# A change to a kernel

A Trainium2 kernel in raw Bass. Each change is traced through the code before it is run; then its result is given, and at the end why.

## The inputs

From the reference program:

~~~python
D_MODEL = 1024
BATCH = 1
SEQ = 256
DEPTH = 2
BLOCK = 128
MLA_HEADS = 8
MLA_NOPE = 64
MLA_ROPE = 32
MLA_V = 64
MLA_Q_RANK = 256
MLA_KV_RANK = 128
ROPE_BASE = 10000.0
CONV_CH = 256
CONV_GROUPS = 4
CONV_WIDTH = 31
SWA_HEADS = 4
SWA_KV_HEADS = 2
SWA_HEAD_DIM = 64
WINDOW = 128
MLA_OUT = MLA_HEADS * MLA_V
SWA_OUT = SWA_HEADS * SWA_HEAD_DIM
D_MIX = MLA_OUT + CONV_CH + SWA_OUT
IN_SPLITS = (MLA_Q_RANK, MLA_KV_RANK, MLA_ROPE, 2 * CONV_CH,
             SWA_HEADS * SWA_HEAD_DIM, SWA_KV_HEADS * SWA_HEAD_DIM, SWA_KV_HEADS * SWA_HEAD_DIM)
D_IN = 256 + 128 + 32 + 512 + 256 + 128 + 128
N_SUBKEYS = 128
N_EXPERTS = N_SUBKEYS * N_SUBKEYS
PEER_HEADS = 8
PEER_QDIM = 256
PEER_TOPK = 16
DN_ALPHA = (2 * DEPTH) ** 0.25
DN_BETA = (8 * DEPTH) ** -0.25
EPS = 1e-6
ADA_SCALE = 0.1
kernel_name = "hybrid_mla_conformer_swa_peer_deepnorm"
_drawn_inputs = setup_inputs
def setup_inputs(seed: int = 0) -> dict:
    key = jax.random.key(seed)
    ks = jax.random.split(key, 32)
    f32 = jnp.float32
    L, D = DEPTH, D_MODEL
    def nrm(k, shape, scale):
        return jax.random.normal(k, shape, f32) * scale
    def gain(k, shape):
        return 1.0 + 0.02 * jax.random.normal(k, shape, f32)
    return {
        "x": nrm(ks[0], (BATCH, SEQ, D), 1.0),
        "c": nrm(ks[1], (BATCH, D), 1.0),
        "w_ada": nrm(ks[2], (L, D, 6 * D), ADA_SCALE * D ** -0.5),
        "b_ada": nrm(ks[3], (L, 6 * D), 0.02),
        "w_in": nrm(ks[4], (L, D, D_IN), D ** -0.5),
        "g_q": gain(ks[5], (L, MLA_Q_RANK)),
        "w_uq": nrm(ks[6], (L, MLA_Q_RANK, MLA_HEADS * (MLA_NOPE + MLA_ROPE)), MLA_Q_RANK ** -0.5),
        "g_kv": gain(ks[7], (L, MLA_KV_RANK)),
        "w_ukv": nrm(ks[8], (L, MLA_KV_RANK, MLA_HEADS * (MLA_NOPE + MLA_V)), MLA_KV_RANK ** -0.5),
        "w_dw": nrm(ks[9], (L, CONV_WIDTH, CONV_CH), CONV_WIDTH ** -0.5),
        "b_dw": nrm(ks[10], (L, CONV_CH), 0.02),
        "g_conv": gain(ks[11], (L, CONV_CH)),
        "b_conv": nrm(ks[12], (L, CONV_CH), 0.02),
        "w_pw": nrm(ks[13], (L, CONV_CH, CONV_CH), CONV_CH ** -0.5),
        "b_pw": nrm(ks[14], (L, CONV_CH), 0.02),
        "sinks": nrm(ks[15], (L, SWA_HEADS), 1.0),
        "w_o": nrm(ks[16], (L, D_MIX, D), DN_BETA * D_MIX ** -0.5),
        "g_ln1": gain(ks[17], (L, D)),
        "b_ln1": nrm(ks[18], (L, D), 0.02),
        "w_pq": nrm(ks[19], (L, D, PEER_HEADS * PEER_QDIM), D ** -0.5),
        "sub_keys": nrm(ks[20], (L, PEER_HEADS, 2, N_SUBKEYS, PEER_QDIM // 2), (PEER_QDIM // 2) ** -0.5),
        "u_tab": nrm(ks[21], (L, N_EXPERTS, D), D ** -0.5),
        "v_tab": nrm(ks[22], (L, N_EXPERTS, D), DN_BETA),
        "g_ln2": gain(ks[23], (L, D)),
        "b_ln2": nrm(ks[24], (L, D), 0.02),
    }
def setup_inputs(seed=0):
    import zlib
    import numpy as np
    out = dict(_drawn_inputs(seed))
    spreads = {}
    factors = {'g_q': 4.278, 'g_kv': 3.329, 'g_conv': 2.699, 'b_conv': 3.123, 'sinks': 5.752}
    for name, (base, spread) in spreads.items():
        noise = np.random.default_rng([zlib.crc32(name.encode()), seed]).standard_normal(out[name].shape)
        drawn = base * np.exp(spread * noise) if base else spread * noise
        out[name] = __import__('jax').numpy.asarray(drawn.astype(out[name].dtype))
    for name, factor in factors.items():
        out[name] = (out[name] * factor).astype(out[name].dtype)
    return out
~~~

## The kernel

This version passes the check below. Parts that the changes do not touch are left out, as marked.

~~~python
import concourse.bass as bass
from concourse import mybir
from concourse.alu_op_type import AluOpType as ALU
from contextlib import ExitStack
F32 = mybir.dt.float32
U32 = mybir.dt.uint32
ACT = mybir.ActivationFunctionType
AX = mybir.AxisListType
P = 128
LAYERS = 2
D = 1024
SEQ = 256
TB = SEQ // P
KC = D // P
Q_RANK, KV_RANK, ROPE, CONV, TAPS = 256, 128, 32, 256, 31
MH, NOPE, MV = 8, 64, 64
# ... lines 17 to 25 left out
PH, PK, TOPK, NSUB = 8, 128, 16, 128
# ... lines 27 to 36 left out
NCAND = sum(na * nb for _, na, nb in RECTS)
TOKS = P // TOPK
RUNS = P // TOKS
QUAD = 32
PER_QUAD = QUAD // TOKS
# ... lines 42 to 45 left out
C_SIN = C_COS + TB * ROPE // 2
C_IOTA = C_SIN + TB * ROPE // 2
C_ONES = C_IOTA + NCAND
C_LOW = C_ONES + P
C_HIGH = C_LOW + TOKS
C_COLUMN = C_HIGH + RUNS
C_PICKROW = C_COLUMN + PER_QUAD * QUAD
C_END = C_PICKROW + 1
Z_IDX, Z_COEF = 0, RUNS
# ... lines 55 to 61 stand in the diff
ADA_CHUNKS = 6 * D // ADA_N
# ... lines 63 to 68 stand in the diff
LAST_SLOT = TURNS * TOPK
def head_of(g):
    o = g % PH
    return o if g // PH % TB == 0 else PH - 1 - o
def wpq_loads():
    held, user, loads = {}, {}, []
    for g in range(TURNS):
        what = (g // (PH * TB), head_of(g))
        b = what[1] % 2
        if held.get(b) != what:
            loads.append((g, what[0], what[1], user.get(b)))
            held[b] = what
        user[b] = g
    return loads
def wpq_count(g):
    b = head_of(g) % 2
# ... lines 85 to 91 stand in the diff
BACK_X = {0: 118, 1: 82, 2: 82, 3: 82}
def gate_slot(m):
    return (m + 1) * PH * TOPK - (1 if m < BLOCKS - 1 else 20)
def bank_uses():
    uses = []
    def use(slot, *names):
        uses.extend((slot, name) for name in names)
    for l in range(LAYERS):
        for c in range(ADA_CHUNKS):
            use(ada_slot(l, c), ("ad", l, c))
            use(ada_slot(l, c) + 1.25, ("as", l, c))
    for m in range(BLOCKS):
        l, t = divmod(m, TB)
        b = BASE[m]
        for rel, names in ((5, "xa"), (6, "xb"), (8, "p0 p1 p2"), (24, "ra rb" if l else ""), (25, "sq sk"),
                           (27, "cn"), (28, "glu" if t else "glu wd"), (30, "q0 q1"), (31, "kv0 kv1"),
                           (36, "hq0 hq1"), (37, "hk0 hk1"), (39, "s0 s1 s2"), (41, "s3 s4 s5" if t else ""),
                           (46, "pt0 pt1 pt2"), (48, "pt3 pt4 pt5" if t else ""), (51, "o0 o1"),
                           (53, "ot0 ot1"), (56, "cr"), (58, "pw"), (59, "g0 g1"), (61, "w0 w1"), (79, "na nb"),
                           (SK_SLOT.get(m, 0), "" if t else "sk0 sk1 sk2 sk3"),
# ... lines 112 to 114 left out
    return [name for _, name in sorted(uses, key=lambda u: u[0])]
def in_slot_order(*jobs):
    ahead = [[next(job), n, job] for n, job in enumerate(jobs)]
    def upto(slot):
        while ahead:
            first = min(ahead, key=lambda a: (a[0], a[1]))
            if first[0] > slot:
                break
            try:
                first[0] = next(first[2])
            except StopIteration:
                ahead.remove(first)
    return upto
# ... lines 128 to 136 left out
def build(nc, x, c, w_ada, b_ada, w_in, g_q, w_uq, g_kv, w_ukv, w_dw, b_dw, g_conv, b_conv, w_pw,
          b_pw, sinks, w_o, g_ln1, b_ln1, w_pq, sub_keys, u_tab, v_tab, g_ln2, b_ln2, consts, out):
    ctx = ExitStack()
    with ctx:
        def sb(name, shape, dt=F32):
            return ctx.enter_context(nc.sbuf_tensor(name, shape, dt))
        cst = sb("cst", [P, C_END])
        ring = sb("ring", [P, UR + VR, D])
        xs = sb("xs", [P, TB, D])
        h = sb("h", [P, TB, D])
# ... lines 147 to 153 stand in the diff
        vrows = sb("vrows", [P, TB, MH, MV])
        vs = sb("vs", [P, TB, SKV * SD])
        ksT = sb("ksT", [P, SKV, SEQ])
        rows3 = sb("rows3", [P, AH * 2 * P])
        hc = sb("hc", [P, CC, PAD + P])
        rowbuf = sb("rowbuf", [P, ADA_N])
        cdiag = sb("cdiag", [P, DIAGS, P])
        modc = sb("modc", [P, LAYERS, COLS_B])
        colT = sb("colT", [P, LAYERS * (COLS_B + 4 * KC)])
        lift = sb("lift", [P, KC])
        ccol = sb("ccol", [P, KC])
        cpad = sb("cpad", [P, 2, P])
# ... lines 166 to 203 left out
        place = sb("place", [P, 2, RUNS, QUAD])
# ... lines 205 to 215 left out
        column_mask = cst[:, C_COLUMN:C_COLUMN + PER_QUAD * QUAD].rearrange("p (s m) -> p s m", s=PER_QUAD)
        def view(t, lo, *shape):
            n = 1
            for d in shape:
                n *= d
            ap = t[:, lo:lo + n]
            if len(shape) == 2:
                return ap.rearrange("p (a b) -> p a b", a=shape[0])
            if len(shape) == 3:
                return ap.rearrange("p (a b c) -> p a b c", a=shape[0], b=shape[1])
            return ap
        def rows(ap, parts, shape):
            return ap[0:parts].rearrange("p (a b) -> p a b", a=shape)
        def over(ap, n):
# ... lines 230 to 236 stand in the diff
        wukv = view(small, 1536, MH * (NOPE + MV))
        wpw = view(small, 2560, CC, CONV)
        raw_b, raw_ln = skT[0:LAYERS * COLS_B, 0, :], skT[0:4 * LAYERS * KC, 1, :]
        pT = view(win, 0, AH, 2, P)
        qrows = view(win, 3072, MH, QK)
        krows = view(win, 3840, MH, QK)
        qTh = view(win, 4608, MH, P)
        qsT = view(win, 5632, SH, P)
        cqT = view(win, 6144, 2, P)
        ckvT = view(win, 6400, P)
        crow = view(win, 6528, CONV)
        hnT = view(win, 6784, CC, P)
        sk_raw = view(win, 0, 2 * PH, PK)
        last_rows = view(win, 0, 2, D)
        S = view(rows3, 0, AH, 2 * P)
        proj = view(rows3, 0, O_VS)
        mixjunk = view(rows3, 1536, 512)
        rT = view(rows3, 2048, KC, P)
# ... lines 255 to 264 stand in the diff
        use_of = {name: u for u, name in enumerate(order)}
        def mcol(l, part, k):
            return modc[:, l, part * KC + k:part * KC + k + 1]
        def ln_cols(which, l):
            lo = LAYERS * COLS_B + (which * LAYERS + l) * KC
            return colT[:, lo:lo + KC]
        def ln_col(which, l, k):
            return ln_cols(which, l)[:, k:k + 1]
        def run_of(k):
            return PER_QUAD * (k % (P // QUAD)) + k // (P // QUAD)
        def conv_step(j):
            return j // CC, j % CC
        XN_ORDER = [(1, 0), (1, 1), (2, 0), (1, 2), (2, 1), (1, 3), (2, 2), (2, 3)]
# ... lines 278 to 284 stand in the diff
        u_used gelu_out coef_ready coef_turned place_ready v_used y_made y_out out_ready out_stored""".split()
        s = {n: ctx.enter_context(nc.semaphore(n)) for n in names}
        u_in = [ctx.enter_context(nc.semaphore(f"u_in{i}")) for i in range(UR)]
        v_in = [ctx.enter_context(nc.semaphore(f"v_in{i}")) for i in range(VR)]
        def full(eng, name):
            eng.wait_ge(s["bank_full"], use_of[name] + 1)
            return SHARED[use_of[name] % 3]
        def out_of(name):
            return s[f"bank_out{use_of[name] % 3}"]
        def taken(eng, name):
            eng.wait_ge(out_of(name), use_of[name] // 3 + 1)
        block = ctx.enter_context(nc.Block())
        u_flat = u_tab.rearrange("l e d -> (l e) d")
        v_flat = v_tab.rearrange("l e d -> (l e) d")
# ... lines 299 to 315 stand in the diff
                sp.dma_start(wukv, w_ukv[l]).then_inc(got, 16)
                sp.dma_start(wpw, w_pw[l].rearrange("(k p) n -> p k n", p=P)).then_inc(got, 16)
                sp.dma_start(wdraw[0:1, :], b_dw[l:l + 1, :]).then_inc(got, 16)
                sp.dma_start(wdraw[1:1 + TAPS, :], w_dw[l]).then_inc(got, 16)
                sp.dma_start(cols[:, 0:2], g_q[l].rearrange("(k p) -> p k", p=P), allow_slow_non_contiguous=True).then_inc(got, 16)
                sp.dma_start(cols[:, 2:3], g_kv[l].rearrange("(k p) -> p k", p=P), allow_slow_non_contiguous=True).then_inc(got, 16)
                for j, w in enumerate((g_conv, b_conv, b_pw)):
                    sp.dma_start(cols[:, 3 + 2 * j:5 + 2 * j], w[l].rearrange("(k p) -> p k", p=P),
                                 allow_slow_non_contiguous=True).then_inc(got, 16)
                sp.dma_start(sinkb[:, :], sinks[l:l + 1, :].to_broadcast([P, SH])).then_inc(got, 16)
            def startup():
                yield BASE[0]
                sp.dma_start(cst[:, :], consts).then_inc(s["consts_in"], 16)
                sp.dma_start(ccol[:, :], c.rearrange("b (k p) -> p (b k)", p=P), allow_slow_non_contiguous=True).then_inc(s["c_in"], 16)
                ada_load(0, 0)
                sp.dma_start(raw_b, b_ada.rearrange("l (j p) -> (l j) p", p=P)).then_inc(s["rows_in"], 16)
                for j, w in enumerate((g_ln1, b_ln1, g_ln2, b_ln2)):
# ... lines 333 to 361 stand in the diff
                for k in range(WIN_SLOTS):
                    win_load(m, k)
                for k in range(WIN_SLOTS, KC):
                    yield BASE[m] + 9 + 2 * (k - WIN_SLOTS)
                    sp.wait_ge(s["win_used"], 3 * m + k - WIN_SLOTS + 1)
                    win_load(m, k)
            def second_layer():
# ... lines 369 to 387 stand in the diff
                    sp.dma_start(last_rows[:, j, :], w[1:2, :].to_broadcast([P, D])).then_inc(s["ln_in"], 16)
            def query_weights():
                for g, l, hd, last in wpq_loads():
                    if last is not None:
                        yield TOPK * (last - 3) + 13
                        sp.wait_ge(s["q_made"], last + 1)
                        wpq_load(l, hd)
            def stores():
                for t in range(TB):
# ... lines 397 to 405 stand in the diff
        def _(pool):
            def gather_u(g, k):
                n = g * TOPK + k
                if k == 0:
                    pool.wait_ge(s["idx_ready"], g + 1)
                if n >= UR:
                    pool.wait_ge(s["u_used"], n - UR + 1)
# ... lines 413 to 416 left out
            def gather_v(g, k):
# ... lines 418 to 420 left out
                if n >= VR:
                    pool.wait_ge(s["v_used"], n - VR + 1)
                nc.gpsimd.indirect_dma_start(
                    out=ring[:, UR + n % VR, :], out_offset=None, in_=v_flat,
                    in_offset=bass.IndirectOffsetOnAxis(ap=vidx[:, g % 2, run_of(k):run_of(k) + 1], axis=0)
                ).then_inc(v_in[n % VR], 16)
            full(pool, ("ad", 0, ADA_CHUNKS - 1))
# ... lines 428 to 434 left out
        def _(act):
# ... lines 436 to 438 left out
            def normalise(to, src, st):
# ... lines 440 to 443 left out
                return f(to, src, ACT.Identity, scale=st[:, 2:3], bias=st[:, 3:4])
            def modulation(l):
                for k in range(ADA_CHUNKS):
                    yield ada_slot(l, k) + 0.75
                    if k:
                        full(act, ("as", l, k - 1))
                    bank = full(act, ("ad", l, k))
                    copy(rowbuf[:, :], bank[:, :]).then_inc(out_of(("ad", l, k)), 1)
            def second_norm(m, b):
                t = m % TB
                last = m == BLOCKS - 1
                if not last:
# ... lines 456 to 458 left out
                    copy(h[:, t, 512:D], Y[1][:, :]).then_inc(s["y_out"], 1)
# ... lines 460 to 466 left out
            def mixing(m, b):
                l, t = divmod(m, TB)
                cut = slice(t * P, (t + 1) * P)
                for half, name in enumerate(("xa", "xb")):
                    yield b + 6 + half
                    act.wait_ge(s["cols_ready"], 4 * l + 1)
                    bank = full(act, (name, m))
                    for k in range(4):
                        kk = 4 * half + k
                        e = f(hT[:, kk, cut], bank[:, k * P:(k + 1) * P], ACT.Identity,
                              scale=mcol(l, SC1, kk), bias=mcol(l, SH1, kk))
                    if l:
                        for k in range(4):
                            kk = 4 * half + k
                            e = f(rT[:, kk, :], bank[:, k * P:(k + 1) * P], ACT.Identity,
                                  scale=ln_col(G_LN2, l - 1, kk), bias=ln_col(B_LN2, l - 1, kk))
# ... lines 483 to 498 left out
                if l:
                    yield b + 24.5
                    for n, name in enumerate(("ra", "rb")):
# ... lines 502 to 507 left out
                for q, (lo, n) in enumerate(((O_CQ, Q_RANK), (O_CKV, KV_RANK))):
# ... lines 509 to 514 left out
                copy(ksT[0:SD, :, cut], rows(bank[:, 0:2 * P], SD, 2)).then_inc(out_of(("sk", m)), 1)
                yield b + 28
                act.wait_ge(s["small_in"], 16 * SMALL_LOADS * (l + 1))
# ... lines 518 to 531 left out
                taken(act, ("wd", TB * l))
# ... lines 533 to 555 left out
                def heads_out(what, to):
                    for n in range(2):
                        bank = full(act, (f"{what}{n}", m))
                        copy(to[0:QK, 4 * n:4 * n + 4, :], rows(bank, QK, 4)).then_inc(out_of((f"{what}{n}", m)), 1)
                for d in range(33, 52):
# ... lines 561 to 564 left out
                    if d == 38:
                        heads_out("hk", kTh[:, :, cut])
# ... lines 567 to 574 left out
                    if d == 47 or (d == 49 and t):
                        for n in range(3) if d == 47 else range(3, 6):
                            bank = full(act, (f"pt{n}", m))
                            if t:
                                to = pT[:, 2 * n:2 * n + 2, :, :].rearrange("p a b c -> p (a b c)")
                                e = copy(to, bank[:, :])
# ... lines 581 to 586 left out
                copy(hT[:, 0:4, cut], rows(bank, P, 4)).then_inc(out_of(("ot0", m)), 1)
                bank = full(act, ("ot1", m))
                copy(hT[:, 6:8, cut], rows(bank[:, 0:2 * P], P, 2)).then_inc(out_of(("ot1", m)), 1)
# ... lines 590 to 599 left out
                bank = full(act, ("pw", m))
                for n in range(CC):
                    e = f(hT[:, 4 + n, cut], bank[:, n * P:(n + 1) * P], ACT.Identity, bias=cols[:, 7 + n:8 + n])
                e.then_inc(out_of(("pw", m)), 1)
# ... lines 604 to 614 left out
                act.wait_ge(s["cols_ready"], 4 * l + 3)
                banks = [full(act, ("na", m)), full(act, ("nb", m))]
                for kk in range(KC):
                    e = f(hT[:, kk, cut], banks[kk // 4][:, kk % 4 * P:(kk % 4 + 1) * P], ACT.Identity,
                          scale=mcol(l, SC2, kk), bias=mcol(l, SH2, kk))
                e.then_inc(s["h2T_out"], 1)
                for kk in range(KC):
                    e = f(rT[:, kk, :], banks[kk // 4][:, kk % 4 * P:(kk % 4 + 1) * P], ACT.Identity,
                          scale=ln_col(G_LN1, l, kk), bias=ln_col(B_LN1, l, kk))
                    if kk % 4 == 3:
                        e.then_inc(out_of(("na" if kk < 4 else "nb", m)), 1)
# ... lines 626 to 629 left out
                for rel, pair, to in sorted(back, key=lambda e: e[0]):
                    yield b + rel
                    for n, name in enumerate(pair):
                        bank = full(act, (name, m))
                        copy(to[:, t, n * 512:(n + 1) * 512], bank[:, :]).then_inc(out_of((name, m)), 1)
# ... lines 635 to 658 left out
            f(ccol[:, :], ccol[:, :], ACT.Silu).then_inc(s["cs_ready"], 1)
# ... lines 660 to 663 left out
            upto = in_slot_order(modulation(0), mixing(0, BASE[0]), mixing(1, BASE[1]), modulation(1),
# ... lines 665 to 682 left out
        def _(dve):
            v = nc.vector
            chain = Chain(dve, s["dve_chain"])
            def statistics(src, n, st, at, done):
                parts = max(1, n // 512)
                for q in range(parts):
                    cut = slice(q * (n // parts), (q + 1) * (n // parts))
# ... lines 690 to 697 left out
            def modulation(l):
# ... lines 699 to 706 left out
                for k in range(ADA_CHUNKS):
# ... lines 708 to 722 left out
                    if k in (3, 5, 9, 11):
                        chain.sync()
                        dve.sem_inc(s["cols_ready"], 1)
            def second_norm(m, b):
# ... lines 727 to 733 left out
                else:
                    dve.wait_ge(s["y_made"], m + 1)
                    for n in range(2):
                        cut = slice(n * 512, (n + 1) * 512)
# ... lines 738 to 753 left out
            def mixing(m, b):
                l, t = divmod(m, TB)
                xt, ht = xs[:, t, :], h[:, t, :]
                half = ROPE // 2
# ... lines 758 to 775 left out
                sin = cst[:, C_SIN + t * half:C_SIN + (t + 1) * half]
                k1 = proj[:, O_KR:O_KR + half]
                k2 = proj[:, O_KR + half:O_KR + ROPE]
                for q, (a_, b_) in enumerate(((k1, cos), (k2, sin), (k1, sin), (k2, cos))):
                    chain(v.tensor_tensor(krot[:, q, :], a_, b_, ALU.mult))
                taken(dve, ("q1", m))
                q1 = qrows[:, :, NOPE:NOPE + half]
                q2 = qrows[:, :, NOPE + half:QK]
                tmp = [rows(mixjunk[:, q * MH * half:(q + 1) * MH * half], P, MH) for q in range(4)]
                for q, (a_, b_) in enumerate(((q1, cos), (q2, sin), (q1, sin), (q2, cos))):
# ... lines 786 to 792 left out
                chain(v.tensor_copy(krows[:, :, NOPE:NOPE + half], over(krot[:, 0, :], MH)))
                v.tensor_copy(krows[:, :, NOPE + half:QK], over(krot[:, 2, :], MH)).then_inc(s["rope_ready"], 1)
# ... lines 795 to 808 left out
                dve.wait_ge(s["small_in"], 16 * SMALL_LOADS * (l + 1))
# ... lines 810 to 827 left out
                bank = full(dve, ("o1", m))
                v.tensor_tensor(rows(ht[:, 512:768], P, SH), rows(bank[:, 0:256], P, SH), each(rinv[:, MH:AH], SD),
                                ALU.mult).then_inc(out_of(("o1", m)), 1)
# ... lines 831 to 840 left out
                for n in range(2):
                    cut = slice(n * 512, (n + 1) * 512)
                    bank = full(dve, (f"w{n}", m))
                    v.scalar_tensor_tensor(ht[:, cut], grow[:, cut], 1.0, bank[:, :], ALU.add, ALU.mult
                                           ).then_inc(out_of((f"w{n}", m)), 1)
                taken(dve, ("w0", m))
                taken(dve, ("w1", m))
# ... lines 848 to 850 left out
                statistics(xt, D, stat, 14, s["ln_stats"])
            def picks(g, part):
# ... lines 853 to 874 left out
                elif part == 3:
                    chain(v.tensor_scalar(topf[:, 0, :], topf[:, 0, :], float(NSUB), float(NEXP * (g // (PH * TB))),
# ... lines 877 to 889 left out
                elif part < 7:
                    lo = (part - 5) * (TOPK // 2)
                    cut = slice(lo, lo + TOPK // 2)
                    chain(v.tensor_tensor(eq, each(posf[:, cut], NCAND), over(iota_row, TOPK // 2), ALU.is_equal))
# ... lines 894 to 896 left out
                    chain(v.tensor_reduce(eidf[:, cut], eq, AX.X, ALU.add))
# ... lines 898 to 903 left out
            def pairs(to, of):
                lo = 0
                for a, na, nb in RECTS:
                    chain(v.tensor_tensor(rows(to[:, lo:lo + na * nb], P, na), each(of[:, 0, a:a + na], nb),
                                          over(of[:, 1, 0:nb], na), ALU.add))
                    lo += na * nb
            def product(g, k):
# ... lines 911 to 914 left out
                v.scalar_tensor_tensor(ring[:, n % UR, :], ring[:, n % UR, :], 1.0, h[:, g // PH % TB, :], ALU.mult,
# ... lines 916 to 932 left out
            def placements(g):
                dve.wait_ge(s["coef_turned"], g + 1)
                for q in range(P // QUAD):
                    lo = q * PER_QUAD
                    e = v.tensor_tensor(place[:, g % 2, lo:lo + PER_QUAD, :], column_mask,
                                        each(Z_BANK[:, Z_COEF + lo:Z_COEF + lo + PER_QUAD], QUAD), ALU.mult)
# ... lines 939 to 941 left out
            chain(v.memset(cpad[:, :, :], 0.0))
            chain.sync()
            for n in range(2):
                v.tensor_copy(cpad[:, n, 0:QUAD], ccol[:, n * (KC - 1):n * (KC - 1) + 1].to_broadcast([P, QUAD])
                              ).then_inc(s["cpad_ready"], 1)
            dve.wait_ge(s["cols_out"], 1)
            upto = in_slot_order(modulation(0), mixing(0, BASE[0]), mixing(1, BASE[1]), modulation(1),
                                 second_norm(0, BASE[2]), mixing(2, BASE[2]), second_norm(1, BASE[3]), mixing(3, BASE[3]),
                                 second_norm(2, (BLOCKS - 1) * P), second_norm(3, LAST_SLOT))
            for i in range(-2, TURNS):
                for k in range(TOPK):
# ... lines 953 to 958 left out
                    upto(i * TOPK + k)
# ... lines 960 to 963 left out
            upto(LAST_SLOT + P)
        @block.tensor
        def _(pe):
            mm = nc.tensor.matmul
# ... lines 968 to 976 left out
            def filled(e):
                e.then_inc(s["bank_full"], 1)
            def spread(l, part, names):
                for n, name in enumerate(names):
                    bank = fill(name)
                    for k in range(4):
                        e = mm(bank[:, k * P:(k + 1) * P], mcol(l, part, 4 * n + k).to_broadcast([P, P]), ident,
                               start=True, stop=True)
                    filled(e)
            def turned(names, src):
                for n, name in enumerate(names):
                    bank = fill(name)
                    for k in range(4):
                        e = tr(bank[:, k * P:(k + 1) * P], src(4 * n + k), ident)
                    filled(e)
            def modulation(l):
# ... lines 993 to 1007 stand in the diff
                    bank = fill(("as", l, k))
                    taken(pe, ("ad", l, k))
                    for q in range(ADA_C):
                        e = mm(bank[:, q:q + 1], rowbuf[:, q * P:(q + 1) * P], pick_rows, start=True, stop=True)
                    filled(e)
            def gate(m):
                l = m // TB
                yield gate_slot(m)
                pe.wait_ge(s["cols_ready"], 4 * l + 4)
                spread(l, GT2, (("l0", m), ("l1", m)))
            def mixing(m, b):
                l, t = divmod(m, TB)
                cut = slice(t * P, (t + 1) * P)
                for half, name in enumerate(("xa", "xb")):
                    yield b + 5 + half
                    if l == 0:
                        pe.wait_ge(s["x_in"], 16)
                    else:
                        pe.wait_ge(s["xn_out"], xn_count(2, m - TB))
                    bank = fill((name, m))
                    for k in range(4):
                        kk = 4 * half + k
                        e = tr(bank[:, k * P:(k + 1) * P], xs[:, t, kk * P:(kk + 1) * P], ident)
                    filled(e)
                for k in range(KC):
# ... lines 1033 to 1035 left out
                    if k == 0:
                        banks = [fill((f"p{n}", m)) for n in range(3)]
                    slot = k % WIN_SLOTS
                    pe.wait_ge(s[f"win_in{slot}"], 16 * (2 * m + k // WIN_SLOTS + 1 if slot < 3 else m + 1))
                    for n in range(3):
                        e = mm(banks[n][:, 0:PROJ_N], hT[:, k, cut], win_w[slot][:, n * PROJ_N:(n + 1) * PROJ_N],
                               start=k == 0, stop=k == KC - 1)
                        if k == KC - 1:
                            filled(e)
                    if k < KC - WIN_SLOTS:
                        e.then_inc(s["win_used"], 1)
                if l:
                    yield b + 24
                    turned((("ra", m), ("rb", m)), lambda kk: rT[:, kk, :])
# ... lines 1050 to 1055 left out
                filled(e)
# ... lines 1057 to 1059 left out
                filled(e)
# ... lines 1061 to 1065 left out
                filled(e)
# ... lines 1067 to 1071 left out
                filled(e)
                pe.wait_ge(s["small_in"], 16 * SMALL_LOADS * (l + 1))
                if t == 0:
# ... lines 1075 to 1077 left out
                    filled(e)
                yield b + 30
                taken(pe, ("cn", m))
                for n in range(2):
                    bank = fill((f"q{n}", m))
                    for k in range(2):
                        e = mm(bank[:, 0:4 * QK], cqT[:, k, :], wuq[:, k, n * 4 * QK:(n + 1) * 4 * QK],
                               start=k == 0, stop=k == 1)
                    filled(e)
                yield b + 31
                for n in range(2):
                    bank = fill((f"kv{n}", m))
                    filled(mm(bank[:, :], ckvT, wukv[:, n * 512:(n + 1) * 512], start=True, stop=True))
                def taps(j0, j1):
                    for j in range(j0, min(j1, CONV_STEPS)):
                        k, n = conv_step(j)
                        q = CONV_STEPS * m + j
                        if j == 0:
# ... lines 1096 to 1098 left out
                            mm(CV_BANK[:, 0:CONV], ones[0:1, :], wdraw[0:1, :], start=True, stop=False)
                        pe.wait_ge(s["diag_ready"], q + 1)
                        mm(CV_BANK[:, n * P:(n + 1) * P], hc[:, n, k:k + P], cdiag[:, q % DIAGS, :],
                           start=False, stop=False).then_inc(s["diag_used"], 1)
                        if j == CONV_STEPS - 1:
                            mm(CV_BANK[:, 0:CONV], zero_row, any_row[:, 0:CONV], start=False, stop=True
                               ).then_inc(s["conv_made"], 1)
                def head_scores(a, to):
# ... lines 1107 to 1109 left out
                    return mm(to, q_, k_, start=True, stop=True)
                for d in range(31, 53):
                    yield b + d
                    if d == 36:
# ... lines 1114 to 1116 left out
                        for n in range(2):
# ... lines 1118 to 1120 left out
                            filled(e)
                    if d == 37:
                        for n in range(2):
# ... lines 1124 to 1126 left out
                            filled(e)
                    if d == 39 or (d == 41 and t):
# ... lines 1129 to 1131 left out
                        for n in range(3) if d == 39 else range(3, 6):
# ... lines 1133 to 1136 left out
                            filled(e)
                    if d == 46 or (d == 48 and t):
                        if d == 46:
                            pe.wait_ge(s["exp_out"], m + 1)
                        for n in range(3) if d == 46 else range(3, 6):
                            bank = fill((f"pt{n}", m))
                            for a in range(4):
                                src = S[:, 2 * n + a // 2, a % 2 * P:(a % 2 + 1) * P] if t else S[:, 4 * n + a, P:2 * P]
                                e = tr(bank[:, a * P:(a + 1) * P], src, ident)
                            filled(e)
                    if d == 51:
                        for n in range(3, 6) if t else range(3):
                            taken(pe, (f"pt{n}", m))
                        for part, heads in (("o0", range(MH)), ("o1", range(MH, AH))):
                            bank = fill((part, m))
                            for a in heads:
                                to = bank[:, (a - heads[0]) * MV:(a - heads[0] + 1) * MV]
                                for kb in range(0 if t else 1, 2):
# ... lines 1155 to 1157 left out
                                    e = mm(to, pT[:, a, kb, :], val, start=kb == 0 or t == 0, stop=kb == 1)
                            filled(e)
                    taps(3 * (d - 31), 3 * (d - 30))
                yield b + 53
                taken(pe, ("o1", m))
# ... lines 1163 to 1166 left out
                filled(e)
# ... lines 1168 to 1170 left out
                filled(e)
# ... lines 1172 to 1176 left out
                filled(e)
                yield b + 58
                taken(pe, ("cr", m))
                bank = fill(("pw", m))
                for n in range(CC):
                    for k in range(CC):
                        e = mm(bank[:, n * P:(n + 1) * P], wpw[:, k, n * P:(n + 1) * P], hnT[:, k, :],
                               start=k == 0, stop=k == CC - 1)
                filled(e)
# ... lines 1186 to 1195 stand in the diff
                        taken(pe, ("ot1", m))
# ... lines 1197 to 1205 stand in the diff
                yield b + 79
                pe.wait_ge(s["xn_out"], xn_count(1, m))
                turned((("na", m), ("nb", m)), lambda kk: xs[:, t, kk * P:(kk + 1) * P])
                if SK_SLOT.get(m) == 80:
                    yield b + 80
                    keys(m)
                def back_x():
                    taken(pe, ("nb", m))
                    taken(pe, ("na", m))
                    turned((("rc", m), ("rd", m)), lambda kk: rT[:, kk, :])
                def back_h():
                    pe.wait_ge(s["h2T_out"], m + 1)
                    turned((("ha", m), ("hb", m)), lambda kk: hT[:, kk, cut])
# ... lines 1219 to 1221 left out
            def keys(m):
                pe.wait_ge(s["skr_in"], 16 * (m // TB + 1))
                if m:
                    pe.wait_ge(s["s_made"], PH * m)
                for n in range(4):
                    bank = fill((f"sk{n}", m))
                    for k in range(4):
                        e = tr(bank[:, k * P:(k + 1) * P], sk_raw[:, 4 * n + k, :], ident)
                    filled(e)
            def query_products(g, ks):
# ... lines 1232 to 1236 left out
                t = g // PH % TB
                for k in ks:
                    e = mm(Q_BANK[:, 0:2 * PK], hT[:, k, t * P:(t + 1) * P], wpq_w[head_of(g) % 2][:, k, :],
                           start=k == 0, stop=k == KC - 1)
                if ks[-1] == KC - 1:
# ... lines 1242 to 1247 left out
            def query_scores(g):
                pe.wait_ge(s["qT_out"], g + 1)
                if g % (PH * TB) == 0:
                    for n in range(4):
                        taken(pe, (f"sk{n}", g // PH))
                for q in range(2):
                    e = mm(Q_BANK[:, q * P:(q + 1) * P], qT2[:, q, :], skT[:, head_of(g) * 2 + q, :], start=True, stop=True)
                e.then_inc(s["s_made"], 1)
            def turn_index(g):
# ... lines 1257 to 1261 left out
                mm(Z_BANK[:, Z_IDX:Z_IDX + RUNS], spread_idx[:, :, :].rearrange("p a k -> p (a k)"), high_mask,
                   start=True, stop=True).then_inc(s["idx_turned"], 1)
            def turn_coef(g):
                pe.wait_ge(s["coef_ready"], g + 1)
                pe.wait_ge(s["vidx_ready"], g + 1)
                mm(Z_BANK[:, Z_COEF:Z_COEF + RUNS], spread_coef[:, :, :].rearrange("p a k -> p (a k)"), high_mask,
                   start=True, stop=True).then_inc(s["coef_turned"], 1)
            def weigh(g, ks):
                for k in ks:
                    pe.wait_ge(v_in[k % VR], 16 * ((g * TOPK + k) // VR + 1))
                if ks[0] == 0:
                    pe.wait_ge(s["place_ready"], g + 1)
                for n in range(2):
                    for k in ks:
                        lo = QUAD * (run_of(k) // PER_QUAD)
                        e = mm(Y[n][lo:lo + QUAD, :], place[:, g % 2, run_of(k), :],
                               ring[:, UR + k % VR, n * 512:(n + 1) * 512],
                               start=False, stop=False, tile_position=(0, lo))
                        if n == 1:
                            e.then_inc(s["v_used"], 1)
            def clear_sums(m):
# ... lines 1283 to 1286 left out
                for n in range(2):
                    mm(Y[n][:, :], zero_row, any_row, start=True, stop=False)
            def close_sums():
                for n in range(2):
                    e = mm(Y[n][:, :], zero_row, any_row, start=False, stop=True)
# ... lines 1292 to 1295 left out
            n = 4 * LAYERS * KC
# ... lines 1297 to 1299 left out
            upto = in_slot_order(modulation(0), modulation_columns(0), mixing(0, BASE[0]), mixing(1, BASE[1]),
                                 modulation(1), modulation_columns(1), gate(0), mixing(2, BASE[2]), gate(1), mixing(3, BASE[3]), gate(2), gate(3))
            for i in range(-3, TURNS):
# ... lines 1303 to 1306 left out
                for k in range(TOPK):
                    if i >= 0 and k % 2:
                        weigh(i, (k - 1, k))
                    upto(i * TOPK + k)
# ... lines 1311 to 1321 left out
def shape_constants(np):
# ... lines 1323 to 1329 left out
    half = ROPE // 2
    inv = (1.0 / (np.float32(10000.0) ** (np.arange(0, ROPE, 2, dtype=np.float32) / np.float32(ROPE)))).astype(np.float32)
    for t in range(TB):
        ang = (np.arange(t * P, (t + 1) * P, dtype=np.float32)[:, None] * inv[None, :]).astype(np.float32)
        k[:, C_COS + t * half:C_COS + (t + 1) * half] = np.cos(ang)
        k[:, C_SIN + t * half:C_SIN + (t + 1) * half] = np.sin(ang)
# ... lines 1336 to 1339 left out
    m = np.arange(QUAD)[None, :]
    for q in range(PER_QUAD):
        k[:, C_COLUMN + q * QUAD:C_COLUMN + (q + 1) * QUAD] = TOKS * q + i // TOPK == m
    k[:, C_PICKROW:C_PICKROW + 1] = i % QUAD == 0
    return k
_INS = ["x", "c", "w_ada", "b_ada", "w_in", "g_q", "w_uq", "g_kv", "w_ukv", "w_dw", "b_dw", "g_conv", "b_conv",
        "w_pw", "b_pw", "sinks", "w_o", "g_ln1", "b_ln1", "w_pq", "sub_keys", "u_tab", "v_tab", "g_ln2", "b_ln2"]
def kernel(**inputs):
# ... lines 1348 to 1360 left out
    args.append(nc.dram_tensor("out_0", (1, SEQ, D), _mybir.dt.float32, kind="ExternalOutput").ap())
# ... lines 1362 to 1364 left out
~~~

## The check

Each version is built for the chip and then run in the instruction-level simulator with its race detector on. The run must end, and the outputs must be finite and agree with the reference within bounds. A version can fail by a data race, a semaphore race, a deadlock, NaN or inf, wrong values, a read of memory that it has not written, or a refusal by the build. The simulator fills memory that was never written with NaN and refuses most reads of bytes that still belong to an earlier tile. The race detector takes semaphore waits and drains, with what follows from them, as order. Queue order serves between TensorE's matmuls and transposes, except in the row-tile case below; on another engine it does not order a compute instruction's write after an earlier compute instruction's read, whatever the distance. It also counts as data races, when nothing orders them, two engines on one PSUM bank and 32-partition quadrant, reads included; two matmuls from different row tiles of one tiling mode into one bank and quadrant; and two Pool instructions in which different Q7 cores both read or both write the same 16 partitions, the cores being counted from each operand's start partition. A wait on an engine's compute instruction covers its earlier compute instructions. Most reads of SBUF or PSUM bytes last written under another tensor's name are refused, padding included.

## Change 1, to the kernel above

~~~diff
--- before.py
+++ after.py
@@ -55,7 +55,7 @@
 BLOCKS = LAYERS * TB
 TURNS = BLOCKS * PH
 UR = 4
-VR = 4
+VR = 8
 PICK_PARTS = 8
 SMALL_LOADS = 11
 ADA_N = 512
@@ -63,6 +63,8 @@
 ADA_C = ADA_N // P
 COLS_B = 6 * KC
 WIN_SLOTS = 5
+WO_SLOTS = 4
+WO_ORDER = (0, 1, 2, 3, 6, 7, 4, 5)
 DIAGS = 8
 CONV_STEPS = CC * TAPS
 BASE = (-140, 0, PH * TOPK, 2 * PH * TOPK)
@@ -85,7 +87,7 @@
     return sum(1 for load in wpq_loads() if load[2] % 2 == b and load[0] <= g)
 def ada_slot(l, c):
     if l:
-        return 90 + 3 * c
+        return (84, 94, 104, 114, 123, 130, 137, 144, 151, 158, 214, 225)[c]
     return BASE[0] + (0, 1, 2, 3, 28.5, 33.5, 38.5, 44.5, 49.5, 54.5, 59.5, 75.5)[c]
 SK_SLOT = {0: 76, 2: 80}
 BACK_H = {0: 109, 1: 83, 2: 83, 3: 83}
@@ -147,7 +149,7 @@
         hT = sb("hT", [P, KC, SEQ])
         wpq = sb("wpq", [P, 2, KC * 2 * PK])
         skT = sb("skT", [P, 2 * PH, NSUB])
-        wo = sb("wo", [P, KC * D])
+        wo = sb("wo", [P, WO_SLOTS * D])
         win = sb("win", [P, WIN_SLOTS * D_IN])
         small = sb("small", [P, 1536 + 1024 + 512])
         kTh = sb("kTh", [P, MH, SEQ])
@@ -230,7 +232,7 @@
             return ap.unsqueeze(1).to_broadcast([P, n, ap.shape[1]])
         def each(ap, n):
             return ap.unsqueeze(2).to_broadcast([P, ap.shape[1], n])
-        wo_w = view(wo, 0, KC, D)
+        wo_w = [view(wo, j * D, D) for j in range(WO_SLOTS)]
         win_w = [view(win, j * D_IN, D_IN) for j in range(WIN_SLOTS)]
         wpq_w = [wpq[:, b, :].rearrange("p (k n) -> p k n", k=KC) for b in range(2)]
         wuq = view(small, 0, 2, MH * QK)
@@ -255,10 +257,16 @@
         grow = view(rows3, 0, D)
         eq = view(junk, 0, TOPK // 2, NCAND)
         ring_all = ring[:, :, :].rearrange("p s n -> p (s n)")
-        wo_halves = [view(wo, b * KC * ADA_N, KC, ADA_N) for b in range(2)]
-        ring_halves = [view(ring_all, b * KC * ADA_N, KC, ADA_N) for b in range(2)]
-        def ada_buffer(l, c):
-            return ring_halves[c % 2] if l == 0 and c >= 2 else wo_halves[c % 2]
+        half_n = KC // 2 * ADA_N
+        ada_places = [view(ring_all, b * half_n, KC // 2, ADA_N) for b in range(6)] + \
+            [view(wo, b * half_n, KC // 2, ADA_N) for b in range(2)]
+        def ada_place(l, c, half):
+            if l:
+                return 6 + half, c + 2
+            if c == 3:
+                return 6 + half, 1
+            n = c - (c > 3)
+            return n % 3 * 2 + half, n // 3 + 1
         pb = [ctx.enter_context(nc.psum_tensor(f"pb{i}", [P, 512], F32)) for i in range(8)]
         Y, Q_BANK, Z_BANK, CV_BANK, SHARED = pb[0:2], pb[2], pb[3], pb[4], pb[5:8]
         order = bank_uses()
@@ -278,7 +286,8 @@
         def xn_count(which, m):
             return XN_ORDER.index((which, m)) + 1
         names = """dve_chain act_chain consts_in c_in x_in cs_ready rows_in cols_made cols_out cpad_ready
-        ada_in0 ada_in1 ada_in2 ada_in3 cols_ready win_in0 win_in1 win_in2 win_in3 win_in4 win_used small_in wo_in
+        ada_in0 ada_in1 ada_in2 ada_in3 ada_in4 ada_in5 ada_in6 ada_in7 cols_ready win_in0 win_in1 win_in2 win_in3 win_in4 win_used small_in
+        wo_in0 wo_in1 wo_in2 wo_in3 wo_used
         ln_in skr_in wpq_in0 wpq_in1 bank_full bank_out0 bank_out1 bank_out2 rms_sums rms_inverse rms_out
         glu_ready rope_ready max_ready exp_out diag_ready diag_used conv_made conv_stats crow_out ln_stats xn_out h2T_out
         q_made q_out qT_made qT_out s_made s_out picks_ready gate_out idx_ready idx_spread idx_turned vidx_ready
@@ -299,17 +308,29 @@
         @block.sync
         def _(sp):
             def ada_load(l, c):
-                to = 2 * (l == 0 and c >= 2) + c % 2
-                sp.dma_start(ada_buffer(l, c), w_ada[l].rearrange("(k p) n -> p k n", p=P)[:, :, c * ADA_N:(c + 1) * ADA_N]
-                             ).then_inc(s[f"ada_in{to}"], 16)
+                for half in range(2):
+                    to, _ = ada_place(l, c, half)
+                    rows_ = slice(half * (D // 2), (half + 1) * (D // 2))
+                    src = w_ada[l, rows_, c * ADA_N:(c + 1) * ADA_N].rearrange("(k p) n -> p k n", p=P)
+                    sp.dma_start(ada_places[to], src).then_inc(s[f"ada_in{to}"], 16)
             def win_load(m, k):
                 sp.dma_start(win_w[k % WIN_SLOTS], w_in[m // TB, k * P:(k + 1) * P, :]
                              ).then_inc(s[f"win_in{k % WIN_SLOTS}"], 16)
             def wpq_load(l, hd):
                 src = w_pq[l].rearrange("(k p) n -> p k n", p=P)[:, :, hd * 2 * PK:(hd + 1) * 2 * PK]
                 sp.dma_start(wpq_w[hd % 2], src).then_inc(s[f"wpq_in{hd % 2}"], 16)
-            def wo_load(l):
-                sp.dma_start(wo_w, w_o[l].rearrange("(k p) n -> p k n", p=P)).then_inc(s["wo_in"], 16)
+            def wo_load(m, j):
+                sp.dma_start(wo_w[j % WO_SLOTS], w_o[m // TB, WO_ORDER[j] * P:(WO_ORDER[j] + 1) * P, :]
+                             ).then_inc(s[f"wo_in{j % WO_SLOTS}"], 16)
+            def output_weights(m, slot, after):
+                yield slot
+                full(sp, after)
+                for j in range(WO_SLOTS):
+                    wo_load(m, j)
+                for j in range(WO_SLOTS, KC):
+                    yield BASE[m] + 62 + 2 * (j - WO_SLOTS)
+                    sp.wait_ge(s["wo_used"], WO_SLOTS * m + j - WO_SLOTS + 1)
+                    wo_load(m, j)
             def small_load(l):
                 got = s["small_in"]
                 sp.dma_start(wuq, w_uq[l].rearrange("(k p) n -> p k n", p=P)).then_inc(got, 16)
@@ -333,29 +354,28 @@
                     n = LAYERS * KC
                     sp.dma_start(raw_ln[j * n:(j + 1) * n, :], w.rearrange("l (k p) -> (l k) p", p=P)
                                  ).then_inc(s["rows_in"], 16)
-                ada_load(0, 1)
-                ada_load(0, 2)
-                ada_load(0, 3)
+                for k in range(1, 4):
+                    ada_load(0, k)
                 sp.dma_start(xs[:, :, :], x[0].rearrange("(t p) d -> p t d", p=P)).then_inc(s["x_in"], 16)
                 for k in range(WIN_SLOTS):
                     win_load(0, k)
                 small_load(0)
-                full(sp, ("ad", 0, 2))
-                ada_load(0, 4)
-                full(sp, ("ad", 0, 3))
-                ada_load(0, 5)
-                wo_load(0)
+                for k in range(4, 7):
+                    full(sp, ("ad", 0, k - 4))
+                    ada_load(0, k)
                 for k in range(WIN_SLOTS, KC):
                     sp.wait_ge(s["win_used"], k - WIN_SLOTS + 1)
                     win_load(0, k)
                 for hd in range(2):
                     wpq_load(0, hd)
-                for k in range(6, ADA_CHUNKS):
-                    full(sp, ("ad", 0, k - 2))
+                for k in range(7, ADA_CHUNKS):
+                    yield ada_slot(0, k - 3) + 0.5
+                    full(sp, ("ad", 0, k - 3))
                     ada_load(0, k)
-                    if k == 9:
-                        full(sp, ("o1", 0))
-                        sp.dma_start(sk_raw, sub_keys[0].rearrange("h q n d -> n (h q) d")).then_inc(s["skr_in"], 16)
+            def first_keys():
+                yield BASE[0] + 52
+                full(sp, ("o1", 0))
+                sp.dma_start(sk_raw, sub_keys[0].rearrange("h q n d -> n (h q) d")).then_inc(s["skr_in"], 16)
             def input_weights(m, slot, after):
                 yield slot
                 full(sp, after)
@@ -369,19 +389,19 @@
                 yield 77
                 full(sp, ("w1", 1))
                 ada_load(1, 0)
-                ada_load(1, 1)
                 taken(sp, ("w1", 1))
                 small_load(1)
-                for k in range(2, ADA_CHUNKS):
-                    yield ada_slot(1, k - 2) + 1
-                    full(sp, ("ad", 1, k - 2))
+                for k in range(1, 10):
+                    yield ada_slot(1, k - 1) + 1
+                    full(sp, ("ad", 1, k - 1))
                     ada_load(1, k)
-                yield ada_slot(1, ADA_CHUNKS - 1) + 1
-                full(sp, ("ad", 1, ADA_CHUNKS - 1))
-                wo_load(1)
                 yield BASE[2] + 53
                 full(sp, ("o1", 2))
                 sp.dma_start(sk_raw, sub_keys[1].rearrange("h q n d -> n (h q) d")).then_inc(s["skr_in"], 16)
+                for k in range(10, ADA_CHUNKS):
+                    yield BASE[2] + 77 if k == 10 else ada_slot(1, k - 1) + 1
+                    full(sp, ("w1", 2) if k == 10 else ("ad", 1, k - 1))
+                    ada_load(1, k)
                 yield BASE[3] + 90
                 full(sp, ("pw", 3))
                 for j, w in enumerate((g_ln2, b_ln2)):
@@ -397,9 +417,13 @@
                     yield LAST_SLOT if t else (BLOCKS - 1) * P + 10
                     sp.wait_ge(s["out_ready"], t + 1)
                     sp.dma_start(out[0, t * P:(t + 1) * P, :], xs[:, t, :]).then_inc(s["out_stored"], 16)
-            upto = in_slot_order(startup(), input_weights(1, -62, ("sk3", 0)), query_weights(), second_layer(),
-                                 input_weights(2, BASE[2] - 20, ("pw", 1)), input_weights(3, BASE[3] - 20, ("sk3", 2)),
-                                 stores())
+            upto = in_slot_order(startup(), output_weights(0, BASE[0] + 20, ("ad", 0, 3)), first_keys(),
+                                 input_weights(1, -62, ("sk3", 0)), query_weights(),
+                                 output_weights(1, 30, ("w1", 0)), second_layer(),
+                                 input_weights(2, BASE[2] - 20, ("pw", 1)),
+                                 output_weights(2, BASE[2] + 33, ("ad", 1, 9)),
+                                 input_weights(3, BASE[3] - 20, ("sk3", 2)),
+                                 output_weights(3, BASE[3] + 30, ("ad", 1, ADA_CHUNKS - 1)), stores())
             upto(LAST_SLOT)
             sp.wait_ge(s["out_stored"], 16 * TB)
         @block.gpsimd
@@ -993,15 +1017,18 @@
                 for k in range(ADA_CHUNKS):
                     yield ada_slot(l, k)
                     bank = fill(("ad", l, k))
-                    b = 2 * (l == 0 and k >= 2) + k % 2
-                    pe.wait_ge(s[f"ada_in{b}"], 16 * ((k // 2 + (k < 2)) if l == 0 else k // 2 + 2))
-                    w = ada_buffer(l, k)
-                    mm(bank[:, :], cpad[:, 0, :], w[:, 0, :], start=True, stop=False)
-                    for kk in range(1, KC - 1):
+                    for kk in range(KC):
+                        if kk % 4 == 0:
+                            place_, held = ada_place(l, k, kk // 4)
+                            pe.wait_ge(s[f"ada_in{place_}"], 16 * held)
+                        w = ada_places[place_][:, kk % 4, :]
                         q = kk % 4 * QUAD
-                        mm(bank[q:q + QUAD, :], ccol[:, kk:kk + 1].to_broadcast([P, QUAD]), w[:, kk, :],
-                           start=False, stop=False, tile_position=(0, q))
-                    filled(mm(bank[:, :], cpad[:, 1, :], w[:, KC - 1, :], start=False, stop=True))
+                        if kk in (0, KC - 1):
+                            e = mm(bank[:, :], cpad[:, kk // 4, :], w, start=kk == 0, stop=kk == KC - 1)
+                        else:
+                            mm(bank[q:q + QUAD, :], ccol[:, kk:kk + 1].to_broadcast([P, QUAD]), w,
+                               start=False, stop=False, tile_position=(0, q))
+                    filled(e)
             def modulation_columns(l):
                 for k in range(ADA_CHUNKS):
                     yield ada_slot(l, k) + 1.25
@@ -1186,10 +1213,11 @@
                 yield b + 59
                 pe.wait_ge(s["cols_ready"], 4 * l + 2)
                 spread(l, GT1, (("g0", m), ("g1", m)))
-                for j, k in enumerate((0, 1, 2, 3, 6, 7, 4, 5)):
+                for j, k in enumerate(WO_ORDER):
                     yield b + 61 + 2 * j
+                    slot = j % WO_SLOTS
+                    pe.wait_ge(s[f"wo_in{slot}"], 16 * (2 * m + j // WO_SLOTS + 1))
                     if j == 0:
-                        pe.wait_ge(s["wo_in"], 16 * (l + 1))
                         taken(pe, ("ot0", m))
                         banks = [fill((f"w{n}", m)) for n in range(2)]
                     if j == 4:
@@ -1197,9 +1225,12 @@
                     if j == 6:
                         taken(pe, ("pw", m))
                     for n in range(2):
-                        e = mm(banks[n][:, :], hT[:, k, cut], wo_w[:, k, n * 512:(n + 1) * 512], start=j == 0, stop=j == KC - 1)
+                        e = mm(banks[n][:, :], hT[:, k, cut], wo_w[slot][:, n * 512:(n + 1) * 512],
+                               start=j == 0, stop=j == KC - 1)
                         if j == KC - 1:
                             filled(e)
+                    if j < KC - WO_SLOTS:
+                        e.then_inc(s["wo_used"], 1)
                 if SK_SLOT.get(m) == 76:
                     yield b + 76
                     keys(m)
~~~

### Trace

1. Inventory, in diff order.
 - VR 4 to 8: `ring` and `v_in`. New `WO_SLOTS`, `WO_ORDER`.
 - `ada_slot(1, c)`: a new list, 84 to 158, then 214 and 225. It feeds `bank_uses`, and the PE, ACT, DVE and SP schedules.
 - `wo` halves. `wo_w` becomes four [P, 1024] slots. `ada_places` is eight half-chunks, six in `ring` and two in `wo`; `ada_place` gives place and count.
 - Semaphores `ada_in4..7`, `wo_in0..3` and `wo_used` are added, `wo_in` removed.
 - SP: `ada_load` in halves, `wo_load(m, j)`, `output_weights`, `first_keys`, rewritten `startup` and `second_layer`.
 - PE: the modulation loop over kk and the output projection by slots.

2. Space. `ring` gains 4 x 1024 x 4 = 16384 bytes per partition, and `wo` loses 4 x 1024 x 4 = 16384. The net is zero. Six places of 4 x 512 = 2048 elements are 12288 = 12 x 1024, exactly `ring`; two are 4096, exactly `wo`.

3. Places and counts, layer 0. c=0,1,2 take pairs (0,1), (2,3), (4,5) with held 1; c=3 takes (6,7), held 1. c=4,5,6 return to the three pairs, held 2; c=7,8,9 held 3; c=10,11 take (0,1), (2,3), held 4. Loads 4..6 wait for `("ad", 0, k - 4)`, loads 7..11 for `k - 3`. Load 7 overwrites c=4 and waits for 4; load 11 overwrites c=8 and waits for 8. Each previous reader is covered. Layer 1 always uses (6,7) with held c+2, so c=0 waits for 32, the second load of that place. The counts agree.

4. PE modulation arithmetic. Half 1 holds rows 512..1023, indexed by kk%4, so kk=5 reads rows 640..767, matching `ccol[:, 5]`. kk=0 and kk=7 use `cpad[:, 0]` and `cpad[:, 1]` as earlier. The values stay the same, and all tiles sit at row 0.

5. Output weights. For m=0, j=0..3 load after `("ad", 0, 3)`, the last use of `wo` by layer 0's modulation. j=4 waits `wo_used` >= 1, raised after both matmuls of j=0; j=7 waits for 4. For m=3, j=7 waits for 16, and PE then asks `wo_in3` >= 16 x (6+1+1) = 128, the eighth load. Row `WO_ORDER[j]` is loaded and multiplied with `hT[:, k]` for the same k. m=1 is guarded by `("w1", 0)`, m=2 by `("ad", 1, 9)`, m=3 by `("ad", 1, 11)`. Chunk 10 of layer 1 waits for `("w1", 2)`. The sharing of `wo` is ordered.

6. V ring. Slot n % 8 equals k % 8 because TOPK is 16, and `gather_v` waits for `v_used` >= n - 7. The Pool waits for `("ad", 0, 11)` before gathers, so layer 0's modulation has left all twelve slots. The guard of `vidx` is in left-out lines. Nothing printed goes wrong here.

7. SP order. `first_keys` at -88 waits for `("o1", 0)`, made by PE at -89. `second_layer` k=1 at 85 waits for a PE event at 84, k=9 at 152 for one at 151, k=10 at 205 for `w1` of m=2, completed at 128+75 = 203. Every SP wait trails its PE event.

8. Shared banks are next, since the new slots move `ad` and `as` between other uses. Use u takes bank u % 3. `taken` and `full` number uses by `order`, which sorts by slot. Ties: `ad` 9 at 158 equals m=2's `q0 q1` at 128+30. Both `bank_uses` and the PE job list put modulation first, so this tie agrees.

9. Does any chunk fall where mixing holds all three banks? For m=2, b=128. `(8, "p0 p1 p2")` places these at 136: `if k == 0: banks = [fill((f"p{n}", m)) for n in range(3)]`. They are finished only with `if k == KC - 1: filled(e)`. The yields in this k loop are among the left-out lines inside it. The SP side gives the spacing: win loads at `BASE[m] + 9 + 2 * (k - WIN_SLOTS)` each wait for one PE step's `win_used`, as the wo loads at `+ 62 + 2 *` trail printed PE yields at `b + 61 + 2 * j`. This points to PE steps at b+8+2k, from 136 to 150. The next uses, `ra rb`, are at 152.

10. Layer 1's slots give `ad` 6 at 137 and `ad` 7 at 144, with `as` at 138.25 and 145.25. Both chunks lie inside 136..150. Layer 0's list leaves that span empty (3, as at 4.25, then 28.5), and the old layer 1 slots ended at 123 with `as` at 124.25, below 136.

11. Run by hand at m=2. Let p0, p1, p2 be uses u, u+1, u+2. PE fills them at 136 and issues k=0, then the job list reaches modulation(1) at 137. `fill(("ad", 1, 6))` is use u+3, the same bank as p0. Its body is left out, but sharing three banks requires p0's consumer to have raised `bank_out`. That consumer first needs `full` on p0, which needs the filled matmul of k=7, behind the blocked wait on the same PE queue. PE cannot issue k=1, so p0 is never complete.

12. Could another engine free it? ACT reads a p bank only after `bank_full` >= u+1, and PE raises that only at k=7. Even without the bank wait, `ad` 6 would raise `bank_full` ahead of p0, breaking the numbering. A single-step spacing b+8+k would change nothing: 137 would tie with k=1, and modulation(1) precedes mixing(2). A loop with no yield after k=0 would escape, and the SP pacing speaks against that.

13. The w banks, 189..203, are free of chunks: 158 precedes and 214 follows. `ad` 8 at 151, after the p window, is also harmless.

14. Weighing. Loads, counts, space and values hold. The fault expected is the PE waiting for bank p0 of m=2 while the matmuls that complete p0 stand behind that wait. It does not depend on timing. The remaining doubt is the hidden yield in the k loop. The forecast is a deadlock.

Verdict before the run: it deadlocks (chance of passing: 8 in 100).

### Result

The version deadlocked.

~~~text
DeadlockException: Deadlock detected!
simulate(): machine quiescent with 9 timeline(s) still parked — deadlock:
  Core 0: PE waits for ACT, ACT waits for PE.
  Core 0: PE is stuck at I-11733 (EventSemaphore, just before kernel.py:1027): bank_out0 (Sem136) is 43 and must be >= 44. ACT I-5199 (TensorCopy, kernel.py:475) would add 1, but ACT is stuck at it; 36 more instructions would add to it.
  Core 0: ACT is stuck at I-5199 (TensorCopy, kernel.py:475): bank_full (Sem135) is 129 and must be >= 133. PE I-11742 (Matmult, kernel.py:1027) would add 1, but comes 8 instructions after I-11733, where PE is stuck; 108 more instructions would add to it.
  Core 0: DVE is stuck at I-7385 (TensorTensor, kernel.py:735): bank_full (Sem135) is 129 and must be >= 134. PE I-11742 (Matmult, kernel.py:1027) would add 1, but comes 8 instructions after I-11733, where PE is stuck; 108 more instructions would add to it.
  Core 0: PL is stuck at I-1545 (RegisterMove, just before kernel.py:437): u_used (Sem166) is 156 and must be >= 157. DVE I-7389 (TensorScalarPtr, kernel.py:939) would add 1, but comes 2 instructions after I-7385, where DVE is stuck; 355 more instructions would add to it.
  Core 0: SP is stuck at I-216 (DMACopy, kernel.py:315): bank_full (Sem135) is 129 and must be >= 133. PE I-11742 (Matmult, kernel.py:1027) would add 1, but 
~~~

## Trying a fix

Step 11 found it: PE's missing 44th `bank_out0` is p0's release, and `bank_full` 129 leaves uses 129 to 131, p0 to p2, unfilled; ACT's 133 is `ad` 6, DVE's 134 its `as`. Chunks 6 to 9 must leave m=2's mixing; the slots before gate(0) are free.

~~~diff
--- before.py
+++ after.py
@@ -88,5 +88,5 @@
 def ada_slot(l, c):
     if l:
-        return (84, 94, 104, 114, 123, 130, 137, 144, 151, 158, 214, 225)[c]
+        return (84, 88, 92, 96, 100, 105, 110, 114, 118, 123, 214, 225)[c]
     return BASE[0] + (0, 1, 2, 3, 28.5, 33.5, 38.5, 44.5, 49.5, 54.5, 59.5, 75.5)[c]
 SK_SLOT = {0: 76, 2: 80}
~~~

Chunks 0 to 9 now finish with `as` at 124.25, before gate(0) at 127 and p0 at 136, so no `ad` or `as` enters the three-bank window. The table feeds PE, ACT, DVE, SP and `bank_uses`. Place counts stay c+2, `output_weights` for m=2 still follows `ad` 9, and space is unchanged. Chunks 10 and 11 stay after m=2's printed bank uses. The remaining risk is a later fault that the deadlock hid, in the reloads of `wo` or the wider V ring. Chance of passing: 85 in 100.

The patched version passed the check.

The check passes with one line patched (not run on a chip), so that line cures the fault. "Chunks 6 to 9 must leave" is too wide: only 6 and 7 lie between 136 and 150, and no run tested moving those two alone. That the slots before gate(0) "are free", and the numbering of p0 to p2, rest partly on left-out lines. Given up: the wider slot spacing, and layer 1's chunks 6 to 9 spread into m=2's mixing; chunks 10 and 11 keep their slots.

## Why change 1 failed

A group that takes all three rotating banks must be finished before its queue takes another: a take waits for the bank's earlier use to be read out, and that use must first be filled by the same queue. Before the change, `90 + 3 * c` ended at 123, and layer 0's list left the p window empty. A chip would be harmed: it runs the same in-order waits, and the Trainium skill's page on debugging hangs lists unsatisfiable semaphore waits as a cause.

The trace in hindsight. Steps 9 to 11 decided it.

Step 7 is false where it says "Every SP wait trails its PE event". `startup` has yielded only `BASE[0]` = -140 when load 6 waits for `("ad", 0, 2)`, which PE issues at -138; its `win_used` waits are inline as well. This does no harm here.

Steps 9, 11 and 12 leaned on the left-out body of `fill` and the yields of the k loop. The stall settles that doubt: PE did switch to the chunk with the p banks unfinished. The spacing of the k steps, and so the window's end at 150, stays inferred from the SP loads. Step 13 on chunk 8 at 151 was never tested: the failing run stopped before it, and the patched version moves that chunk to 118.

To carry over. When a job's slots are moved on a queue that interleaves several jobs over a few rotating banks, check each group that is completed only in a later step: between its take and its completion, the queue may make no more other takes than the number of banks the group leaves free, and may complete none of them where, as here, one count (`bank_full`) numbers the fills in the order of the takes. A group that holds all the banks allows none; `w0` and `w1` hold two of the three, and a chunk's `ad` and `as` together would block there too.
